# A change to a kernel

A Trainium2 kernel in raw Bass. Each change is traced through the code before it is run; then its result is given, and at the end why.

## The inputs

From the reference program:

~~~python
D_MODEL = 1024
BATCH = 1
SEQ = 512
DEPTH = 2
HEAD_DIM = 128
N_Q_HEADS = D_MODEL // HEAD_DIM
N_KV_HEADS = N_Q_HEADS // 4
W_ATT = N_Q_HEADS * HEAD_DIM
W_KV = N_KV_HEADS * HEAD_DIM
W_SC = D_MODEL
SC_WIDTH = 3
W_CF = D_MODEL
CF_WIDTH = 31
GRID_W = 64
Q_BLOCK = 128
ROPE_THETA = 10000.0
RMS_EPS = 1e-6
LN_EPS = 1e-5
SPLITS = (W_SC, W_SC, W_SC, W_SC,
          W_ATT, W_KV, W_KV, W_ATT,
          W_CF, W_CF, W_CF,
          D_MODEL, D_MODEL, D_MODEL)
P_IN = sum(SPLITS)
kernel_name = "hybrid_conv_gqa_conformer_encoder"
_drawn_inputs = setup_inputs
def setup_inputs(seed: int = 0) -> dict:
    key = jax.random.key(seed)
    ks = jax.random.split(key, 16)
    f32 = jnp.float32
    L, D = DEPTH, D_MODEL
    def nrm(k, shape, scale):
        return jax.random.normal(k, shape, f32) * scale
    return {
        "x": nrm(ks[0], (BATCH, SEQ, D), 1.0),
        "norm_pre": 1.0 + nrm(ks[1], (L, D), 0.05),
        "norm_post": 1.0 + nrm(ks[2], (L, D), 0.05),
        "w_in": nrm(ks[3], (L, D, P_IN), D ** -0.5),
        "conv_a_w": nrm(ks[4], (L, SC_WIDTH, W_SC), SC_WIDTH ** -0.5),
        "q_norm": 1.0 + nrm(ks[5], (L, HEAD_DIM), 0.05),
        "k_norm": 1.0 + nrm(ks[6], (L, HEAD_DIM), 0.05),
        "conv_c_w": nrm(ks[7], (L, CF_WIDTH, W_CF), CF_WIDTH ** -0.5),
        "conv_c_b": nrm(ks[8], (L, W_CF), 0.02),
        "ln_c_g": 1.0 + nrm(ks[9], (L, W_CF), 0.05),
        "ln_c_b": nrm(ks[10], (L, W_CF), 0.02),
        "w_out_a": nrm(ks[11], (L, W_SC, D), W_SC ** -0.5),
        "w_out_b": nrm(ks[12], (L, W_ATT, D), W_ATT ** -0.5),
        "w_out_c": nrm(ks[13], (L, W_CF, D), W_CF ** -0.5),
        "w_o": nrm(ks[14], (L, D, D), D ** -0.5),
    }
def setup_inputs(seed=0):
    import zlib
    import numpy as np
    out = dict(_drawn_inputs(seed))
    spreads = {}
    factors = {'q_norm': 8.0, 'k_norm': 8.0, 'ln_c_b': 4.606}
    for name, (base, spread) in spreads.items():
        noise = np.random.default_rng([zlib.crc32(name.encode()), seed]).standard_normal(out[name].shape)
        drawn = base * np.exp(spread * noise) if base else spread * noise
        out[name] = __import__('jax').numpy.asarray(drawn.astype(out[name].dtype))
    for name, factor in factors.items():
        out[name] = (out[name] * factor).astype(out[name].dtype)
    return out
~~~

## The kernel

This version passes the check below. Parts that the changes do not touch are left out, as marked.

~~~python
from contextlib import ExitStack
import numpy as np
import concourse.bass as bass
from concourse import mybir
from concourse.alu_op_type import AluOpType as ALU
F32 = mybir.dt.float32
F32R = mybir.dt.float32r
ACT = mybir.ActivationFunctionType
AX_X = mybir.AxisListType.X
P = 128
D = 1024
SEQ = 512
DEPTH = 2
KC = D // P
TB = SEQ // P
HEADS = KC
KV_HEADS = 2
GROUP = HEADS // KV_HEADS
TAPS_A, TAPS_C = 3, 31
# ... lines 20 to 27 left out
UT = len(UNIT_TILES)
GROUP_SLABS = 2 + GROUP * UT
GROUP_USES = TB + GROUP * UT
SLAB_A = KV_HEADS * GROUP_SLABS
USE_A = KV_HEADS * GROUP_USES
SLAB_B, USE_B = SLAB_A + 2 * KC, USE_A + 2 * KC
SLAB_G, USE_G = SLAB_B + 2 * KC, USE_B + 2 * KC
SLAB_C, USE_C = SLAB_G + KC, USE_G + KC
SLAB_O, USE_O = SLAB_C + 2 * KC, USE_C + 2 * KC
HALVES = 2
LAYER_SLABS = SLAB_O + 2
OWN_O = (0, 1, 4, 5, 6, 7)
O_ORDER = ((0, 0), (1, 0), (0, 1), (1, 1), (2, 0), (2, 1), (3, 0), (3, 1))
LAYER_USES = USE_O + len(O_ORDER)
BANKS = 4
LAYER_TURNS = LAYER_USES // BANKS
# ... lines 44 to 57 left out
    for gate, out in (("m_a", "w_out_a"), ("m_b", "w_out_b")):
# ... lines 59 to 66 left out
def encoder_kernel(nc, x, slabs, o_slabs, params, pre_gain, post_gain, ident, rot, cos, sin, residual, out):
    with ExitStack() as ctx:
        def sb(name, shape, dt=F32, where=ctx):
            return where.enter_context(nc.sbuf_tensor(name, shape, dt))
        def sem(name):
            return ctx.enter_context(nc.semaphore(name))
# ... lines 73 to 79 left out
        p2_hi, p2_lo = sb("p2_hi", [P, KC, SEQ], F32R), sb("p2_lo", [P, KC, SEQ], F32R)
        cc = sb("cc", [P, KC + 1, SEQ])
        c_sum = cc[:, 0, :]
        xres = cc[:, 1:KC + 1, :].rearrange("p (t a) n -> p t (a n)", t=TB)
        raw = sb("raw", [P, 2, KC, P])
        w_hi, w_lo = sb("w_hi", [P, 2, KC, P], F32R), sb("w_lo", [P, 2, KC, P], F32R)
        with ExitStack() as attention_time:
            k_hi, k_lo = (sb(n, [P, SEQ], F32R, attention_time) for n in ("k_hi", "k_lo"))
            v_hi, v_lo = (sb(n, [P, TB, P], F32R, attention_time) for n in ("v_hi", "v_lo"))
            probs = sb("probs", [P, TB, SEQ], F32, attention_time)
            pt_hi, pt_lo = (sb(n, [P, 2, SEQ], F32R, attention_time) for n in ("pt_hi", "pt_lo"))
            with ExitStack() as rotation_time:
                g_hi, g_lo = (sb(n, [P, SEQ], F32R, rotation_time) for n in ("g_hi", "g_lo"))
                r_hi, r_lo = (sb(n, [P, SEQ], F32R, rotation_time) for n in ("r_hi", "r_lo"))
            last_hi, last_lo = (sb(n, [P, KC, P], F32R, attention_time) for n in ("last_hi", "last_lo"))
            rope1, rope2 = (sb(n, [P, SEQ], F32, attention_time) for n in ("rope1", "rope2"))
        k_raw = probs[:, 0, :].rearrange("p (t n) -> p t n", t=TB)
        k_junk = probs[:, 1, 0:P]
        first_hi, first_lo = (a[:].rearrange("p a (b n) -> p (a b) n", n=P) for a in (pt_hi, pt_lo))
        with ExitStack() as y_time:
            y = sb("y", [P, KC, SEQ], F32, y_time)
            sq = sb("sq", [P, 2, SEQ], F32, y_time)
            o_hi = sb("o_hi", [P, 2, KC, P], F32R, y_time)
            with ExitStack() as raw_time:
                o_raw = sb("o_raw", [P, 2, KC, P], F32, raw_time)
# ... lines 105 to 117 left out
        upad = sb("upad", [P, SEQ + 2 * PAD_C])
        axpad = sb("axpad", [P, SEQ + 2 * PAD_A])
        gpre = sb("gpre", [P, D])
        acc1 = sb("acc1", [P, SEQ])
        gate = sb("gate", [P, SEQ])
        ac_sb = sb("ac_sb", [P, SEQ])
        ca = sb("ca", [P, 2, SEQ])
        val = sb("val", [P, SEQ])
        bval = sb("bval", [P, SEQ])
        par = sb("par", [P, PC_N])
        ctap, atap, cbias = sb("ctap", [P, TAPS_C]), sb("atap", [P, TAPS_A]), sb("cbias", [P, 1])
        ident_sb, rot_r = sb("ident_sb", [P, P]), sb("rot_r", [P, P], F32R)
        mean_w = sb("mean_w", [P, P])
        ones = sb("ones", [P, 1])
        ln_eps = sb("ln_eps", [P, 1])
# ... lines 133 to 139 left out
        bank = [ctx.enter_context(nc.psum_tensor(f"bank{i}", [P, SEQ], F32)) for i in range(BANKS)]
        ps_s, ps_t, ps_o, ps_c = (ctx.enter_context(nc.psum_tensor(n, [P, SEQ], F32)) for n in ("ps_s", "ps_t", "ps_o", "ps_c"))
# ... lines 142 to 148 left out
        mm_done, ring_used = sem("mm_done"), sem("ring_used")
        taken = [sem(f"taken{i}") for i in range(BANKS)]
        setup = sem("setup")
        rot_ready, par_ld, taps_ready = sem("rot_ready"), sem("par_ld"), sem("taps_ready")
        x_ready, x_sq, x_ms, x_r, xn_ready, x_tr, h_hi_ready, h_lo_ready = (
            sem(n) for n in ("x_ready", "x_sq", "x_ms", "x_r", "xn_ready", "x_tr", "h_hi_ready", "h_lo_ready"))
# ... lines 155 to 161 left out
        b_tanh, b_val, b_hi, b_lo = (sem(n) for n in ("b_tanh", "b_val", "b_hi", "b_lo"))
# ... lines 163 to 165 left out
        m_tanh, m_val, y_ready, y_hi, y_lo = (sem(n) for n in ("m_tanh", "m_val", "y_ready", "y_hi", "y_lo"))
        ln_mean, ln_xc, ln_sq, ln_sum, ln_var, ln_sd, ln_r = (
            sem(n) for n in ("ln_mean", "ln_xc", "ln_sq", "ln_sum", "ln_var", "ln_sd", "ln_r"))
        n_z, n_n, n_t, n_s, g_t, n_v, n_hi, n_lo = (
            sem(n) for n in ("n_z", "n_n", "n_t", "n_s", "g_t", "n_v", "n_hi", "n_lo"))
# ... lines 171 to 173 left out
        def taken_at(turns, b):
            return turns + b // BANKS + 2
        block = ctx.enter_context(nc.Block())
        @block.sync
        def _(sp):
# ... lines 179 to 189 left out
        def _(pool):
            pool.memset(ones[:], 1.0).then_inc(setup, 1)
            pool.memset(mean_w[:], 1.0 / D).then_inc(setup, 1)
            pool.memset(half_neg[:], -0.5).then_inc(setup, 1)
            pool.memset(ln_eps[:], LN_EPS).then_inc(setup, 1)
# ... lines 195 to 197 left out
            pool.memset(rs[:, 1:2], 0.0).then_inc(mm_done, 2)
            pool.memset(rs[:, 2:3], 0.0).then_inc(c_ready, 1)
            for b in range(BANKS):
                pool.memset(mx[:, b:b + 1], 0.0).then_inc(taken[b], 1)
# ... lines 202 to 204 left out
            def lo(base, s, hi_part=None, to=None):
                if to is None:
                    hi_part, to = w_hi[:, s % 2], w_lo[:, s % 2]
                pool.wait_ge(hi_ready, base + s + 1)
                pool.tensor_tensor(to, raw[:, s % 2], hi_part.bitcast(F32), ALU.subtract)\
                    .then_inc(lo_ready, 1)
            def power(ready, value, out, ms, done):
                pool.wait_ge(ready, value)
# ... lines 213 to 220 left out
            with pool.Fori(0, DEPTH) as l:
                x_power(l, 3)
                def group(g):
                    lo(l * LAYER_SLABS + g * GROUP_SLABS + 2, 0, first_hi, first_lo)
                    power(k_ms, l * KV_HEADS + g + 1, rk[:], ms_k[:], k_r)
                    lo(l * LAYER_SLABS + g * GROUP_SLABS + 2, 1)
                    with pool.Fori(0, GROUP) as i:
                        base = l * LAYER_SLABS + g * GROUP_SLABS + i * UT + 2
                        u = l * HEADS + g * GROUP + i
# ... lines 230 to 236 stand in the diff
                    group(g)
                def stage_slabs(first, n):
                    with pool.Fori(0, n // 2) as j:
                        for s in range(2):
                            lo(l * LAYER_SLABS + first + j * 2, s)
                def own_slab(n):
                    pool.wait_ge(o_hi_ready, l * len(OWN_O) + n + 1)
                    pool.tensor_tensor(own_lo[n], own_raw[n], own_hi[n].bitcast(F32), ALU.subtract)\
# ... lines 245 to 253 stand in the diff
                    power(o_ms, l * TB + t + 1, ro[:, t:t + 1], ms_o[:, t:t + 1], o_r)
                o_power(0)
                o_power(1)
                x_power(l + 1, 0)
# ... lines 258 to 260 left out
                lo((l + 1) * LAYER_SLABS, 0)
                lo((l + 1) * LAYER_SLABS, 1)
                o_power(3)
        @block.scalar
        def _(act):
# ... lines 266 to 274 left out
            def split(base, s, to=None):
                act.wait_ge(slab_ld[s % 2], base * 8 + (s // 2 + 1) * 16)
                act.activation(w_hi[:, s % 2] if to is None else to, raw[:, s % 2], ACT.Copy).then_inc(hi_ready, 1)
            def hi(base, s, use, to=None):
                act.wait_ge(mm_done, use + (s - 1))
                split(base, s, to)
            def x_squares(n, t, ready=None):
                act.wait_ge(*(ready or (x_ready, n * TB + t + 1)))
                act.activation(junk[:], xres[:, t, :], ACT.Square, accum_out=ss_x[:, t:t + 1]).then_inc(x_sq, 1)
            def h_parts(n, t):
                for half in range(2):
                    bank_t = (ps_t, ps_s)[half][:].rearrange("p (c n) -> p c n", c=KC // 2)
# ... lines 287 to 289 left out
            x_squares(0, 0, (xr_ld[0], 16))
            split(0, 0)
            act.wait_ge(x_sq, 1)
            x_squares(0, 1, (xr_ld[1], 16))
            split(0, 1)
            h_parts(0, 0)
            act.wait_ge(x_sq, 2)
            x_squares(0, 2, (xr_ld[2], 16))
            h_parts(0, 1)
            with act.Fori(0, DEPTH) as l:
                def group(g, first_group):
                    base = l * LAYER_SLABS + g * GROUP_SLABS
# ... lines 302 to 310 stand in the diff
                        act.activation(k_junk, bank[t][:, 0:P], ACT.Square, accum_out=ss_k[:, t:t + 1])\
                            .then_inc(k_sq, 1)
                        act.activation(v_hi[:, t, :], bank[t][:, P:2 * P], ACT.Copy).then_inc(v_hi_ready, 1)
# ... lines 314 to 321 stand in the diff
                    if first_group:
                        act.wait_ge(par_ld, l * 16 + 16)
                    def unit(i, first):
                        base = l * LAYER_SLABS + g * GROUP_SLABS + i * UT + 2
                        use = l * LAYER_USES + g * GROUP_USES + i * UT + TB + 2
                        turns = l * LAYER_TURNS + g * (GROUP_USES // BANKS) + i * (UT // BANKS) + 1
# ... lines 328 to 330 left out
                        def exps(t):
                            act.wait_ge(s_nb, u * TB + t + 1)
                            act.activation(probs[:, t, :], ps_s[:], ACT.Exp, bias=nb[:, t:t + 1],
                                           scale=srq[:, t:t + 1], accum_out=rs[:, t:t + 1]).then_inc(s_exp, 1)
# ... lines 335 to 339 left out
                        if first:
                            act.wait_ge(k_tr, kg + 1)
                            act.activation(g_hi[:], ps_t[:], ACT.Copy, scale=par[:, PC_GK:PC_GK + 1]).then_inc(g_hi_ready, 1)
                        hi(base, 2, use)
                        if first:
                            act.wait_ge(roped, rope)
                            act.activation(k_hi[:], rope1[:], ACT.Copy).then_inc(r_hi_ready, 1)
                        act.activation(g_hi[:], bank[0][:], ACT.Copy, scale=par[:, PC_GQ:PC_GQ + 1]).then_inc(g_hi_ready, 1)
                        if first:
                            hi(base, 3, use)
                        act.activation(val[:], bank[0][:], ACT.Square).then_inc(q_sq, 1)
                        if not first:
                            hi(base, 3, use)
                        act.activation(ac_sb[:], bank[1][:], ACT.Copy).then_inc(taken[1], 1)
                        act.wait_ge(roped, rope + 1)
                        act.activation(r_hi[:], rope1[:], ACT.Copy).then_inc(r_hi_ready, 1)
                        hi(base, 4, use)
                        exps(0)
# ... lines 358 to 365 stand in the diff
                        pt_part(1)
                        act.wait_ge(taken[0], taken_at(turns, 4))
                        act.activation(gate[:], bank[1][:], ACT.Tanh, scale=0.5).then_inc(b_tanh, 1)
                        act.wait_ge(a_val, u + 1)
                        act.activation(p1_hi[:, j, :], val[:], ACT.Copy, scale=0.5).then_inc(a_hi, 1)
                        pt_part(2)
                        hi(base, 8, use)
                        act.wait_ge(taken[1], taken_at(turns, 5))
                        act.activation(gate[:], bank[2][:], ACT.Tanh, scale=0.5).then_inc(taken[2], 1)
                        pt_part(3)
                        hi(base, 9, use - 1)
                        act.wait_ge(b_val, u + 1)
                        act.activation(p2_hi[:, j, :], bval[:], ACT.Copy, scale=0.5).then_inc(b_hi, 1)
                    unit(0, True)
                    with act.Fori(1, GROUP) as i:
                        unit(i, False)
# ... lines 382 to 401 stand in the diff
                def load_own(n):
                    act.dma_start(own_raw[n], o_slabs[l, n]).then_inc(o_ld[n], 16)
                def split_own(n):
                    act.wait_ge(o_ld[n], l * 16 + 16)
# ... lines 406 to 437 stand in the diff
                    load_own(n)
                use = l * LAYER_USES + USE_O + 2
                def o_squares(n, x_before):
                    t, half = O_ORDER[n]
                    act.wait_ge(mm_done, use + n + 1)
                    act.wait_ge(x_sq, l * TB + x_before)
                    if n:
                        act.wait_ge(o_sq, l * len(O_ORDER) + n)
                    act.activation(junk[:, 0:SEQ], bank[(2 * t + half) % BANKS][:], ACT.Square,
                                   accum_out=ss_o[:, t, half:half + 1]).then_inc(o_sq, 1)
                def next_squares(t, o_before):
                    act.wait_ge(o_sq, l * len(O_ORDER) + o_before)
                    act.wait_ge(x_sq, (l + 1) * TB + t)
                    x_squares(l + 1, t)
                split_own(2)
                split_own(3)
                o_squares(0, TB)
                split_own(4)
                o_squares(1, TB)
                split_own(5)
# ... lines 458 to 473 left out
        def _(pe):
# ... lines 475 to 480 left out
            def half_tile(slab, s, turns, b, act_hi, act_lo, part, ready=None, slab_hi=None, slab_lo=None):
# ... lines 482 to 484 left out
                if part == 0:
                    pe.wait_ge(lo_ready, slab + s + 3)
                    pe.wait_ge(taken[b % BANKS], free_at(turns, b))
                if ready:
                    pe.wait_ge(*ready)
# ... lines 490 to 492 left out
                if part == 1:
                    mm.then_inc(mm_done, 1)
            def tile(slab, s, turns, b, act_hi=h_hi, act_lo=h_lo):
                half_tile(slab, s, turns, b, act_hi, act_lo, 0)
                half_tile(slab, s, turns, b, act_hi, act_lo, 1)
            def turn_x(n, t):
                pe.wait_ge(xn_ready, n * TB + t + 1)
                for half in range(2):
                    to = (ps_t, ps_s)[half]
# ... lines 502 to 509 left out
            with pe.Fori(0, DEPTH) as l:
                def group(g, first_group):
                    kg = l * KV_HEADS + g
                    base = l * LAYER_SLABS + g * GROUP_SLABS
                    turns = l * LAYER_TURNS + g * (GROUP_USES // BANKS)
                    pe.wait_ge(lo_ready, base + 1 + 3)
                    for t in range(TB):
                        if first_group:
                            pe.wait_ge(h_lo_ready, l * 2 * TB + 2 * (t + 1))
                        pe.wait_ge(taken[t], free_at(turns, t))
# ... lines 520 to 531 left out
                    def unit(i, first):
                        base = l * LAYER_SLABS + g * GROUP_SLABS + i * UT + 2
                        turns = l * LAYER_TURNS + g * (GROUP_USES // BANKS) + i * (UT // BANKS) + 1
# ... lines 535 to 539 left out
                        def scores(t):
# ... lines 541 to 546 left out
                            product(ps_s[:], 0, r_hi[:, ts], r_lo[:, ts], k_hi[:], k_lo[:], True, True).then_inc(s_done, 1)
# ... lines 548 to 588 left out
                        if first:
                            part(5, 0)
                        for b in range(TB):
                            if not first:
# ... lines 593 to 598 left out
                        if not first:
# ... lines 600 to 602 left out
                        if first:
                            pv(TB - 1)
                    unit(0, True)
                    with pe.Fori(1, GROUP) as i:
                        unit(i, False)
# ... lines 608 to 615 stand in the diff
                            tile(base, 2 * s, turns, 2 * s)
                            half_tile(base, 2 * s + 1, turns, 2 * s + 1, in_hi, in_lo, 0, (ready, value - KC // 2))
                            half_tile(base, 2 * s + 1, turns, 2 * s + 1, in_hi, in_lo, 1, (ready, value))
# ... lines 619 to 630 stand in the diff
                def o_product(t, pair, chunks=range(KC), first_time=False, starts=(0, 2), done=mm_done):
                    b = 2 * t + pair // 2
                    to = bank[b % BANKS][:, pair % 2 * 2 * P:(pair % 2 + 1) * 2 * P]
                    ts = slice(t * P, (t + 1) * P)
                    pair_hi, pair_lo = o_pairs[pair]
                    if chunks[0] == 0:
                        if pair == 1:
                            pe.wait_ge(lo_ready, (l + 1) * LAYER_SLABS + 2)
                        else:
                            pe.wait_ge(o_lo_ready, l * len(OWN_O) + (2 if pair == 0 else 2 * pair))
                        if pair in starts:
                            pe.wait_ge(taken[b % BANKS], free_at(turns, b))
                    for k in chunks:
                        if first_time:
                            pe.wait_ge(y_lo, l * KC + k + 1)
                        mm = product(to, k, p2_hi[:, k, ts], p2_lo[:, k, ts], pair_hi[:, :, k, :], pair_lo[:, :, k, :],
# ... lines 647 to 660 left out
                pe.wait_ge(taken[2], free_at(turns, 6))
# ... lines 662 to 667 left out
        def _(dve):
            dve.wait_ge(setup, 6)
            def minus(out, full, scale, hi_part, done):
                return dve.scalar_tensor_tensor(out, full, scale, hi_part.bitcast(F32), ALU.mult, ALU.subtract)\
                    .then_inc(done, 1)
            def conv_c(n, chunk, turns):
                first = n * TAPS_C
                dve.tensor_scalar(ctap[:], par[:, PC_C:PC_C + (KC + 1) * TAPS_C]
                                  .rearrange("p (c t) -> p c t", t=TAPS_C)[:, chunk, :], 0.5, None, ALU.mult)\
                    .then_inc(taps_ready, 1)
                dve.tensor_scalar(cbias[:], par[:, bass.ds(chunk + PC_BIAS, 1)], 1.0, None, ALU.mult)\
                    .then_inc(taps_ready, 1)
                for m in range(TAPS_C):
                    source = upad[:, m:m + SEQ]
                    w = ctap[:, m:m + 1]
                    if m == 0:
                        dve.wait_ge(taken[BANKS - 1], free_at(turns, 0))
                        dve.wait_ge(taps_ready, n * 2 + 2)
                        dve.wait_ge(c_ready, n + 1)
                        dve.tensor_scalar(ps_c[:], source, w, cbias[:], ALU.mult, ALU.add).then_inc(c_step, 1)
                    elif m == 1:
                        dve.tensor_scalar(acc1[:], source, w, None, ALU.mult).then_inc(c_step, 1)
                    else:
                        to = (ps_c if m % 2 == 0 else acc1)[:]
                        dve.wait_ge(c_step, first + m - 1)
                        dve.scalar_tensor_tensor(to, source, w, to, ALU.mult, ALU.add).then_inc(c_step, 1)
                    yield
                dve.wait_ge(c_step, first + TAPS_C)
                dve.tensor_tensor(cc[:, chunk, :], ps_c[:], acc1[:], ALU.add).then_inc(c_ready, 1)
                dve.wait_ge(c_ready, n + 2)
                dve.tensor_tensor(c_sum, c_sum, cc[:, chunk, :], ALU.add).then_inc(c_summed, 1)
            def normed(n, t):
                dve.wait_ge(x_sq, n * TB + t + 1)
                dve.tensor_scalar(ms_x[:, t:t + 1], ss_x[:, t:t + 1], 1.0 / D, RMS_EPS, ALU.mult, ALU.add).then_inc(x_ms, 1)
                if t == 0:
                    dve.wait_ge(pre_ld, n * 16 + 16)
                dve.wait_ge(x_r, n * TB + t + 1)
                if t >= 2:
                    dve.wait_ge(x_tr, n * 2 * TB + 2 * (t - 1))
                dve.scalar_tensor_tensor(xn[t % 2][:], xres[:, t, :], rx[:, t:t + 1], gpre[:], ALU.mult, ALU.mult)\
                    .then_inc(xn_ready, 1)
            def h_rests(n, t):
                for half in range(2):
                    bank_t = (ps_t, ps_s)[half][:].rearrange("p (c n) -> p c n", c=KC // 2)
                    dve.wait_ge(h_hi_ready, n * 2 * TB + 2 * t + half + 1)
                    dve.tensor_tensor(h_lo[:, half * 4:half * 4 + 4, t * P:(t + 1) * P], bank_t,
                                      h_hi[:, half * 4:half * 4 + 4, t * P:(t + 1) * P].bitcast(F32), ALU.subtract)\
                        .then_inc(h_lo_ready, 1)
            normed(0, 0)
            normed(0, 1)
            h_rests(0, 0)
            normed(0, 2)
            h_rests(0, 1)
            dve.wait_ge(xr_ld[TB - 1], 16)
            dve.memset(ri[:, 0:1], 0.0).then_inc(x_ready, TB)
            with dve.Fori(0, DEPTH) as l:
# ... lines 724 to 731 stand in the diff
                        dve.tensor_tensor(v_lo[:, t, :], bank[t][:, P:2 * P], v_hi[:, t, :].bitcast(F32), ALU.subtract)\
# ... lines 733 to 738 stand in the diff
                    dve.wait_ge(k_r, kg + 1)
                    dve.wait_ge(k_copied, kg * TB + TB)
                    for t in range(TB):
                        k_scaled = dve.tensor_scalar(k_raw[:, t, :], k_raw[:, t, :], rk[:, t:t + 1], None, ALU.mult)
                    k_scaled.then_inc(k_norm, 1)
                    def rope(source, gain, n, squared, done):
# ... lines 745 to 748 left out
                        minus(g_lo[:], source, gain, g_hi[:], g_lo_ready)
                        dve.scalar_tensor_tensor(rope1[:], source, gain, cos_sb[:], ALU.mult, ALU.mult).then_inc(done, 1)
                    def rope_end(n, one, value, lo_to, hi_to):
                        dve.wait_ge(rot_done, n)
                        dve.tensor_tensor(rope2[:], ps_t[:], sin_sb[:], ALU.mult).then_inc(rope2_ready, 1)
                        dve.wait_ge(rope2_ready, n)
                        dve.wait_ge(one, value)
                        dve.tensor_tensor(rope1[:], rope1[:], rope2[:], ALU.add).then_inc(roped, 1)
                        dve.wait_ge(r_hi_ready, n)
                        dve.wait_ge(roped, n)
                        dve.tensor_tensor(lo_to[:], rope1[:], hi_to[:].bitcast(F32), ALU.subtract).then_inc(r_lo_ready, 1)
                    def unit(i, first):
                        use = l * LAYER_USES + g * GROUP_USES + i * UT + TB + 2
                        turns = l * LAYER_TURNS + g * (GROUP_USES // BANKS) + i * (UT // BANKS) + 1
# ... lines 763 to 765 left out
                        conv = conv_c(l * (KC + 1) + j, j, turns)
# ... lines 767 to 771 left out
                        def softmax_max(t):
                            dve.wait_ge(s_done, u * TB + t + 1)
                            dve.tensor_reduce(mx[:, t:t + 1], ps_s[:], AX_X, ALU.max).then_inc(s_max, 1)
                            if t == 0:
                                dve.wait_ge(q_r, u + 1)
                                dve.tensor_scalar(srq[:], rq[:], SCALE, None, ALU.mult).then_inc(q_sr, 1)
# ... lines 778 to 781 left out
                        def softmax_end(t):
                            dve.wait_ge(s_exp, u * TB + t + 1)
                            dve.reciprocal(ri[:, t:t + 1], rs[:, t:t + 1]).then_inc(s_ri, 1)
                            dve.wait_ge(s_ri, u * TB + t + 1)
                            dve.tensor_scalar(probs[:, t, :], probs[:, t, :], ri[:, t:t + 1], None, ALU.mult).then_inc(p_ready, 1)
# ... lines 787 to 799 left out
                        dve.tensor_scalar(ms_q[:], ps_s[:, 0:TB], 1.0 / P, RMS_EPS, ALU.mult, ALU.add).then_inc(q_ms, 1)
# ... lines 801 to 807 left out
                        dve.wait_ge(mm_done, use + 3)
                        dve.wait_ge(taken[1], taken_at(turns, 1))
                        dve.tensor_tensor(axpad[:, PAD_A:PAD_A + SEQ], bank[2][:], ac_sb[:], ALU.mult)\
                            .then_inc(taken[2], 1)
# ... lines 812 to 815 left out
                        dve.wait_ge(taken[2], taken_at(turns, 2))
                        dve.wait_ge(a_conv, u * 4 + 1)
                        dve.tensor_scalar(ca[:, 0, :], axpad[:, 0:SEQ], atap[:, 0:1], None, ALU.mult).then_inc(a_conv, 1)
# ... lines 819 to 821 left out
                        for m in (1, 2):
                            dve.wait_ge(a_conv, u * 4 + m + 1)
                            dve.scalar_tensor_tensor(ca[:, 0, :], axpad[:, m:m + SEQ], atap[:, m:m + 1], ca[:, 0, :],
                                                     ALU.mult, ALU.add).then_inc(a_conv, 1)
# ... lines 826 to 828 left out
                        dve.wait_ge(mm_done, use + 4)
                        dve.wait_ge(a_conv, u * 4 + 4)
                        dve.tensor_tensor(ca[:, 0, :], ca[:, 0, :], bank[3][:], ALU.mult)\
                            .then_inc(taken[3], 1)
# ... lines 833 to 837 left out
                        dve.scalar_tensor_tensor(ca[:, 1, :], gate[:], 1.0, bank[0][:], ALU.add, ALU.mult)\
                            .then_inc(taken[0], 1)
                        taps(1)
                        pt_rest(1)
                        dve.wait_ge(taken[0], taken_at(turns, 4))
                        dve.wait_ge(taken[3], taken_at(turns, 3))
                        dve.tensor_tensor(val[:], ca[:, 0, :], ca[:, 1, :], ALU.mult).then_inc(a_val, 1)
# ... lines 845 to 847 left out
                        minus(p1_lo[:, j, :], val[:], 0.5, p1_hi[:, j, :], a_lo)
                        dve.wait_ge(b_tanh, u + 1)
                        dve.scalar_tensor_tensor(ca[:, 1, :], gate[:], 1.0, bank[1][:], ALU.add, ALU.mult)\
                            .then_inc(taken[1], 1)
                        taps(3)
                        pt_rest(3)
                        taps(TAPS_C)
                        dve.wait_ge(pv_done, u * TB + TB)
                        dve.wait_ge(taken[1], taken_at(turns, 5))
                        dve.tensor_tensor(bval[:], ps_o[:], ca[:, 1, :], ALU.mult).then_inc(b_val, 1)
                        dve.wait_ge(b_hi, u + 1)
                        minus(p2_lo[:, j, :], bval[:], 0.5, p2_hi[:, j, :], b_lo)
                        dve.wait_ge(taken[2], taken_at(turns, 6))
                        dve.wait_ge(mm_done, use + 8)
                        dve.scalar_tensor_tensor(upad[:, PAD_C:PAD_C + SEQ], gate[:], 1.0, bank[3][:], ALU.add, ALU.mult)\
                            .then_inc(taken[3], 1)
                    unit(0, True)
                    with dve.Fori(1, GROUP) as i:
                        unit(i, False)
# ... lines 867 to 927 stand in the diff
                    dve.wait_ge(n_s, n + 1)
                    dve.wait_ge(taken[c % BANKS], taken_at(l * LAYER_TURNS + USE_G // BANKS, c))
                    dve.tensor_tensor(bval[:], val[:], ca[:, 0, :], ALU.mult).then_inc(n_v, 1)
# ... lines 931 to 937 stand in the diff
                        .then_inc(o_half, 1)
                def finished(t):
                    n = l * TB + t + 1
                    dve.wait_ge(o_sq, l * len(O_ORDER) + O_ORDER.index((t, 1)) + 1)
                    dve.wait_ge(o_half, n)
                    dve.tensor_scalar(ms_o[:, t:t + 1], ss_o[:, t, 1:2], 1.0 / D, half_ms[:, t:t + 1], ALU.mult, ALU.add)\
# ... lines 944 to 948 left out
                    for half in range(HALVES):
                        b = 2 * t + half
                        cols = slice(half * SEQ, (half + 1) * SEQ)
                        dve.scalar_tensor_tensor(yo[:, t % 2, cols], bank[b % BANKS][:], ro[:, t:t + 1], gpost[:, cols],
                                                 ALU.mult, ALU.mult).then_inc(taken[b % BANKS], 1)
                    for half in range(HALVES):
                        b = 2 * t + half
                        dve.wait_ge(taken[b % BANKS], taken_at(l * LAYER_TURNS + USE_O // BANKS, b))
                    dve.tensor_tensor(xres[:, t, :], xres[:, t, :], yo[:, t % 2, :], ALU.add).then_inc(x_ready, 1)
# ... lines 958 to 1021 left out
~~~

## The check

Each version is built for the chip and then run in the instruction-level simulator with its race detector on. The run must end, and the outputs must be finite and agree with the reference within bounds. A version can fail by a data race, a semaphore race, a deadlock, NaN or inf, wrong values, a read of memory that it has not written, or a refusal by the build. The simulator fills memory that was never written with NaN and refuses most reads of bytes that still belong to an earlier tile.

## Change 1, to the kernel above

~~~diff
--- before.py
+++ after.py
@@ -230,7 +230,7 @@
                         for s in range(2, UT + 2):
                             own = (last_hi[:], last_lo[:]) if s == UT - 1 else ()
                             lo(base, s, *own)
-                            if s == 2:
+                            if s == 3:
                                 power(q_ms, u + 1, rq[:], ms_q[:], q_r)
                 group(0)
                 with pool.Fori(1, KV_HEADS) as g:
@@ -245,9 +245,9 @@
                         .then_inc(o_lo_ready, 1)
                 stage_slabs(SLAB_A + 2, SLAB_G + 2 - SLAB_A)
                 own_slab(0)
-                stage_slabs(SLAB_G + 4, 4)
+                stage_slabs(SLAB_G + 4, 2)
                 own_slab(1)
-                stage_slabs(SLAB_G + 8, SLAB_O + 2 - (SLAB_G + 8))
+                stage_slabs(SLAB_G + 6, SLAB_O + 2 - (SLAB_G + 6))
                 for n in range(2, len(OWN_O)):
                     own_slab(n)
                 def o_power(t):
@@ -302,9 +302,6 @@
                     use = l * LAYER_USES + g * GROUP_USES + 2
                     kg = l * KV_HEADS + g
                     for t in range(TB):
-                        if first_group and t == 0:
-                            act.wait_ge(x_sq, l * TB + 3)
-                            x_squares(l, 3)
                         act.wait_ge(mm_done, use + t + 1)
                         if t:
                             act.wait_ge(k_sq, kg * TB + t)
@@ -314,8 +311,13 @@
                         if first_group:
                             if t in (0, 2):
                                 h_parts(l, 2 + t // 2)
+                            if t == 0:
+                                act.wait_ge(x_sq, l * TB + 3)
+                                x_squares(l, 3)
                             act.dma_start(residual[t * P:(t + 1) * P, :], xres[:, t, :]).then_inc(saved, 16)
                         if t == 1:
+                            if first_group:
+                                act.wait_ge(x_sq, (l + 1) * TB)
                             split(base + 2, 0, first_hi)
                         if t == TB - 1:
                             split(base + 2, 1)
@@ -358,8 +360,11 @@
                         exps(1)
                         hi(base, 5, use)
                         exps(2)
-                        exps(3)
+                        if not first:
+                            exps(3)
                         hi(base, 6, use)
+                        if first:
+                            exps(3)
                         act.activation(gate[:], bank[0][:], ACT.Tanh, scale=0.5).then_inc(a_tanh, 1)
                         pt_part(0)
                         hi(base, 7, use, last_hi[:])
@@ -382,20 +387,24 @@
                 group(0, True)
                 with act.Fori(1, KV_HEADS) as g:
                     group(g, False)
-                def gates(stage_slab, stage_use, squares=False, reload=False):
+                def gate_step(stage_slab, stage_use, jj, s, squares=False):
+                    base = l * LAYER_SLABS + stage_slab + jj * 4
+                    use = l * LAYER_USES + stage_use + jj * 4 + 2
+                    turns = l * LAYER_TURNS + stage_use // BANKS + jj
+                    hi(base, 2 * s + 2, use)
+                    act.wait_ge(taken[(2 * s + 3) % BANKS], taken_at(turns, 2 * s - 1))
+                    act.activation(gate[:], bank[2 * s][:], ACT.Tanh, scale=0.5).then_inc(taken[2 * s], 1)
+                    if squares:
+                        c = jj * 4 + 2 * s
+                        act.wait_ge(ln_sum, l * (KC + 1) + c + 1)
+                        for i in range(2):
+                            act.wait_ge(ln_xc, l * KC + c + i + 1)
+                            act.activation(sq[:, i, :], cc[:, c + i + 1, :], ACT.Square).then_inc(ln_sq, 1)
+                    hi(base, 2 * s + 3, use)
+                def gates(stage_slab, stage_use, reload=False):
                     with act.Fori(0, KC // 2) as jj:
-                        base = l * LAYER_SLABS + stage_slab + jj * 4
-                        use = l * LAYER_USES + stage_use + jj * 4 + 2
-                        turns = l * LAYER_TURNS + stage_use // BANKS + jj
                         for s in range(2):
-                            hi(base, 2 * s + 2, use)
-                            act.wait_ge(taken[(2 * s + 3) % BANKS], taken_at(turns, 2 * s - 1))
-                            act.activation(gate[:], bank[2 * s][:], ACT.Tanh, scale=0.5).then_inc(taken[2 * s], 1)
-                            if squares:
-                                act.wait_ge(ln_xc, l * KC + jj * 2 + s + 1)
-                                act.wait_ge(ln_sum, l * (KC + 1) + jj * 2 + 1)
-                                act.activation(sq[:, s, :], cc[:, jj * 2 + s + 1, :], ACT.Square).then_inc(ln_sq, 1)
-                            hi(base, 2 * s + 3, use)
+                            gate_step(stage_slab, stage_use, jj, s)
                         if reload:
                             act.dma_start(xres[:, jj, :], residual.rearrange("(t p) n -> t p n", p=P)[jj]).then_inc(back_ld, 16)
                 gates(SLAB_A, USE_A)
@@ -406,32 +415,30 @@
                     act.activation(own_hi[n], own_raw[n], ACT.Copy).then_inc(o_hi_ready, 1)
                 act.dma_start(gpost[:], post_gain[l].broadcast_to((P, D))).then_inc(post_ld, 16)
                 load_own(0)
-                gates(SLAB_B, USE_B, True)
+                for jj in range(KC // 2):
+                    if jj == 3:
+                        act.wait_ge(ln_var, l + 1)
+                        act.activation(val[:], ps_s[:], ACT.Sqrt, bias=ln_eps[:]).then_inc(ln_sd, 1)
+                    for s in range(2):
+                        gate_step(SLAB_B, USE_B, jj, s, squares=jj < 2)
                 load_own(1)
                 act.dma_start(gpre[:], pre_gain[l + 1].broadcast_to((P, D))).then_inc(pre_ld, 16)
                 base = l * LAYER_SLABS + SLAB_G
                 use = l * LAYER_USES + USE_G + 2
-                hi(base, 2, use)
-                act.wait_ge(ln_var, l + 1)
-                act.activation(val[:], ps_s[:], ACT.Sqrt, bias=ln_eps[:]).then_inc(ln_sd, 1)
-                hi(base, 3, use)
-                split_own(0)
                 for c in range(KC):
                     n = l * KC + c
                     act.wait_ge(n_n, n + 1)
                     if c:
                         act.wait_ge(n_s, n)
                     act.activation(ac_sb[:], cc[:, c + 1, :], ACT.Tanh, scale=0.5).then_inc(n_t, 1)
-                    act.wait_ge(mm_done, use + c + 1)
+                    hi(base, c + 2, use)
                     if c:
                         act.wait_ge(taken[(c - 1) % BANKS], taken_at(l * LAYER_TURNS + USE_G // BANKS, c - 1))
                     act.activation(gate[:], bank[c % BANKS][:], ACT.Tanh, scale=0.5).then_inc(g_t, 1)
                     act.wait_ge(n_v, n + 1)
                     act.activation(p1_hi[:, c, :], bval[:], ACT.Copy, scale=0.25).then_inc(n_hi, 1)
-                    if c + 4 < KC + 2:
-                        hi(base, c + 4, use)
-                    if c == 3:
-                        split_own(1)
+                    if c in (1, 3):
+                        split_own(c // 2)
                 act.dma_start(par[:], params[l + 1]).then_inc(par_ld, 16)
                 gates(SLAB_C, USE_C, reload=True)
                 for n in range(2, len(OWN_O)):
@@ -608,8 +615,8 @@
                 group(0, True)
                 with pe.Fori(1, KV_HEADS) as g:
                     group(g, False)
-                def projection(slab_at, use_at, ready, value, in_hi, in_lo):
-                    with pe.Fori(0, KC // 2) as jj:
+                def projection(slab_at, use_at, ready, value, in_hi, in_lo, first=0, end=KC // 2):
+                    with pe.Fori(first, end) as jj:
                         base = l * LAYER_SLABS + slab_at + jj * 4
                         turns = l * LAYER_TURNS + use_at // BANKS + jj
                         for s in range(2):
@@ -619,12 +626,13 @@
                 projection(SLAB_A, USE_A, a_lo, l * KC + KC, p1_hi, p1_lo)
                 pe.wait_ge(c_summed, (l + 1) * (KC + 1))
                 pe.matmul(ps_o[:], mean_w[:], c_sum, start=True, stop=True).then_inc(ln_mean, 1)
-                projection(SLAB_B, USE_B, b_lo, l * KC + KC, p2_hi, p2_lo)
-                for c in range(KC):
-                    tile(l * LAYER_SLABS + SLAB_G, c, l * LAYER_TURNS + USE_G // BANKS, c)
-                    if c == 0:
-                        pe.wait_ge(ln_sum, (l + 1) * (KC + 1))
-                        pe.matmul(ps_s[:], mean_w[:], c_sum, start=True, stop=True).then_inc(ln_var, 1)
+                projection(SLAB_B, USE_B, b_lo, l * KC + KC, p2_hi, p2_lo, 0, 3)
+                pe.wait_ge(ln_sum, (l + 1) * (KC + 1))
+                pe.matmul(ps_s[:], mean_w[:], c_sum, start=True, stop=True).then_inc(ln_var, 1)
+                projection(SLAB_B, USE_B, b_lo, l * KC + KC, p2_hi, p2_lo, 3, 4)
+                with pe.Fori(0, 2) as jj:
+                    for c in range(KC // 2):
+                        tile(l * LAYER_SLABS + SLAB_G + jj * 4, c, l * LAYER_TURNS + USE_G // BANKS + jj, c)
                 projection(SLAB_C, USE_C, n_lo, l * KC + KC, p1_hi, p1_lo)
                 turns = l * LAYER_TURNS + USE_O // BANKS
                 o_pairs = ((o_hi, o_lo), (w_hi, w_lo), (alt_hi[:, 0:2], alt_lo[:, 0:2]), (alt_hi[:, 2:4], alt_lo[:, 2:4]))
@@ -724,8 +732,6 @@
                 def group(g, first_group):
                     kg = l * KV_HEADS + g
                     for t in range(TB):
-                        if first_group and t == 0:
-                            normed(l, 3)
                         dve.wait_ge(v_hi_ready, kg * TB + t + 1)
                         dve.wait_ge(k_sq, kg * TB + t + 1)
                         dve.tensor_copy(k_raw[:, t, :], bank[t][:, 0:P]).then_inc(k_copied, 1)
@@ -733,6 +739,8 @@
                             .then_inc(taken[t], 1)
                         if first_group and t in (0, 2):
                             h_rests(l, 2 + t // 2)
+                            if t == 0:
+                                normed(l, 3)
                     if first_group:
                         dve.wait_ge(const_ld, 2 * 16)
                     dve.tensor_scalar(ms_k[:], ss_k[:], 1.0 / P, RMS_EPS, ALU.mult, ALU.add).then_inc(k_ms, 1)
@@ -867,61 +875,58 @@
                 group(0, True)
                 with dve.Fori(1, KV_HEADS) as g:
                     group(g, False)
-                def merged(use_at, n, conv=None):
-                    def two_chunks(jj):
-                        use = l * LAYER_USES + use_at + jj * 4 + 2
-                        turns = l * LAYER_TURNS + use_at // BANKS + jj
-                        for s in range(2):
-                            j = jj * 2 + s
-                            if n == 1:
-                                dve.tensor_tensor(cc[:, j + 1, :], cc[:, j + 1, :], ps_o[:], ALU.subtract).then_inc(ln_xc, 1)
-                            dve.wait_ge(taken[2 * s], taken_at(turns, 2 * s))
-                            dve.wait_ge(mm_done, use + 2 * s + 2)
-                            to = y[:, j, :] if n == 0 else bval[:]
-                            dve.scalar_tensor_tensor(to, gate[:], 1.0, bank[2 * s + 1][:], ALU.add, ALU.mult)\
-                                .then_inc(taken[2 * s + 1], 1)
-                            if n == 1:
-                                dve.wait_ge(ln_sq, l * KC + jj * 2 + s + 1)
-                                dve.wait_ge(ln_sum, l * (KC + 1) + jj * 2 + s + 1)
-                                dve.tensor_tensor(c_sum, c_sum, sq[:, s, :], ALU.add).then_inc(ln_sum, 1)
-                            if n:
-                                dve.wait_ge(taken[2 * s + 1], taken_at(turns, 2 * s + 1))
-                                dve.tensor_tensor(y[:, j, :], y[:, j, :], bval[:], ALU.add).then_inc(y_ready, 1)
-                                dve.wait_ge(y_ready, l * 2 * KC + (n - 1) * KC + jj * 2 + s + 1)
-                            if n == 2:
-                                dve.tensor_scalar(p2_hi[:, j, :], y[:, j, :], 0.5, None, ALU.mult).then_inc(y_hi, 1)
-                                dve.wait_ge(y_hi, l * KC + jj * 2 + s + 1)
-                                minus(p2_lo[:, j, :], y[:, j, :], 0.5, p2_hi[:, j, :], y_lo)
-                            for _ in range(TAPS_C // (KC // 2) + 1 if conv else 0):
-                                next(conv, None)
-                    if conv:
-                        for jj in range(KC // 2):
-                            two_chunks(jj)
-                    else:
-                        with dve.Fori(0, KC // 2) as jj:
-                            two_chunks(jj)
-                merged(USE_A, 0, conv_c(l * (KC + 1) + KC, KC, l * LAYER_TURNS + USE_A // BANKS))
-                dve.wait_ge(ln_mean, l + 1)
-                dve.memset(c_sum, 0.0).then_inc(ln_sum, 1)
-                merged(USE_B, 1)
-                dve.wait_ge(ln_sd, l + 1)
-                dve.reciprocal(acc1[:], val[:]).then_inc(ln_r, 1)
-                dve.wait_ge(ln_r, l + 1)
-                dve.wait_ge(ln_xc, l * KC + KC)
+                def merge_step(use_at, n, jj, s, squares=False):
+                    use = l * LAYER_USES + use_at + jj * 4 + 2
+                    turns = l * LAYER_TURNS + use_at // BANKS + jj
+                    j = jj * 2 + s
+                    if squares:
+                        c = jj * 4 + 2 * s
+                        for i in range(2):
+                            dve.tensor_tensor(cc[:, c + i + 1, :], cc[:, c + i + 1, :], ps_o[:], ALU.subtract).then_inc(ln_xc, 1)
+                        for i in range(2):
+                            dve.wait_ge(ln_sq, l * KC + c + i + 1)
+                            dve.wait_ge(ln_sum, l * (KC + 1) + c + i + 1)
+                            dve.tensor_tensor(c_sum, c_sum, sq[:, i, :], ALU.add).then_inc(ln_sum, 1)
+                    dve.wait_ge(taken[2 * s], taken_at(turns, 2 * s))
+                    dve.wait_ge(mm_done, use + 2 * s + 2)
+                    to = y[:, j, :] if n == 0 else bval[:]
+                    dve.scalar_tensor_tensor(to, gate[:], 1.0, bank[2 * s + 1][:], ALU.add, ALU.mult)\
+                        .then_inc(taken[2 * s + 1], 1)
+                    if n:
+                        dve.wait_ge(taken[2 * s + 1], taken_at(turns, 2 * s + 1))
+                        dve.tensor_tensor(y[:, j, :], y[:, j, :], bval[:], ALU.add).then_inc(y_ready, 1)
+                        dve.wait_ge(y_ready, l * 2 * KC + (n - 1) * KC + jj * 2 + s + 1)
+                    if n == 2:
+                        dve.tensor_scalar(p2_hi[:, j, :], y[:, j, :], 0.5, None, ALU.mult).then_inc(y_hi, 1)
+                        dve.wait_ge(y_hi, l * KC + jj * 2 + s + 1)
+                        minus(p2_lo[:, j, :], y[:, j, :], 0.5, p2_hi[:, j, :], y_lo)
                 def layer_normed(c):
                     n = l * KC + c
                     dve.tensor_tensor(cc[:, c + 1, :], cc[:, c + 1, :], acc1[:], ALU.mult).then_inc(n_z, 1)
                     dve.wait_ge(n_z, n + 1)
                     dve.tensor_scalar(cc[:, c + 1, :], cc[:, c + 1, :], par[:, PC_LNG + c:PC_LNG + c + 1],
                                       par[:, PC_LNB + c:PC_LNB + c + 1], ALU.mult, ALU.add).then_inc(n_n, 1)
-                layer_normed(0)
+                conv = conv_c(l * (KC + 1) + KC, KC, l * LAYER_TURNS + USE_A // BANKS)
+                for j in range(KC):
+                    merge_step(USE_A, 0, j // 2, j % 2)
+                    for _ in range(TAPS_C // (KC // 2) + 1):
+                        next(conv, None)
+                dve.wait_ge(ln_mean, l + 1)
+                dve.memset(c_sum, 0.0).then_inc(ln_sum, 1)
+                for j in range(KC):
+                    if j == 6:
+                        dve.wait_ge(ln_sd, l + 1)
+                        dve.reciprocal(acc1[:], val[:]).then_inc(ln_r, 1)
+                        dve.wait_ge(ln_r, l + 1)
+                    if j >= 6:
+                        for c in range(j % 2 * 4, j % 2 * 4 + 4):
+                            layer_normed(c)
+                    merge_step(USE_B, 1, j // 2, j % 2, squares=j < 4)
                 for c in range(KC):
                     n = l * KC + c
                     dve.wait_ge(n_n, n + 1)
                     dve.wait_ge(n_t, n + 1)
                     dve.scalar_tensor_tensor(ca[:, 0, :], ac_sb[:], 1.0, cc[:, c + 1, :], ALU.add, ALU.mult).then_inc(n_s, 1)
-                    if c + 1 < KC:
-                        layer_normed(c + 1)
                     dve.wait_ge(g_t, n + 1)
                     dve.scalar_tensor_tensor(val[:], gate[:], 1.0, bank[c % BANKS][:], ALU.add, ALU.mult)\
                         .then_inc(taken[c % BANKS], 1)
@@ -931,7 +936,9 @@
                     dve.wait_ge(n_hi, n + 1)
                     dve.wait_ge(n_v, n + 1)
                     minus(p1_lo[:, c, :], bval[:], 0.25, p1_hi[:, c, :], n_lo)
-                merged(USE_C, 2)
+                with dve.Fori(0, KC // 2) as jj:
+                    for s in range(2):
+                        merge_step(USE_C, 2, jj, s)
                 def half_square(t):
                     dve.wait_ge(o_sq, l * len(O_ORDER) + O_ORDER.index((t, 0)) + 1)
                     dve.tensor_scalar(half_ms[:, t:t + 1], ss_o[:, t, 0:1], 1.0 / D, RMS_EPS, ALU.mult, ALU.add)\
~~~

### Trace

1. Inventory, in diff order.
- Pool `unit`: `power(q_ms...)` after `lo(base,3)`; `rq`, `ms_q`, `q_r`.
- Pool stage C-norm: `own_slab(1)` two slabs earlier; `o_hi_ready`, `o_lo_ready`.
- Scalar `group`: `x_squares(l,3)` after `h_parts(l,2)`; new wait on `x_sq` at t=1; `junk`, `ss_x`.
- Scalar `unit`: in the first unit `exps(3)` after `hi(base,6)`; `probs`, `ps_s`, `rs`.
- Scalar `gates` becomes `gate_step`; squares in pairs during jj 0 and 1 of stage B; Sqrt at jj 3; `gate`, `sq`, `ln_sq`, `val`, `ln_sd`.
- Scalar normalisation loop: one `hi(base,c+2,use)` per chunk; `split_own` at c 1 and 3; `gate`, `ac_sb`.
- PE: `projection` split at jj 3, `ln_var` matmul between; G tiles in a loop.
- Vector: `normed(l,3)` after `h_rests(l,2)`; `merge_step`; all `layer_normed` calls moved into j 6 and 7 of stage B; `cc`, `c_sum`, `acc1`, `n_n`.

2. Pool `power(q_ms, u+1, ...)` at s=3. Can `lo(base,3)` wait on `q_r`? It waits `hi_ready >= base+4`. Scalar issues `hi(base,3,use)` on `mm_done >= use+2`, tiles 0 and 1 only. Squaring of q is next to it and needs only tile 0. `q_r` is first needed by `dve.wait_ge(q_r, u + 1)`, before `exps(0)`, and `hi(base,4)` stands earlier than `exps(0)` on Scalar. In the old order `lo(base,3)` already followed `q_ms`, so the q sum precedes tile 3 on PE. No cycle.

3. Own slabs. Scalar: c=0 splits G+2, c=1 G+3 then own 0, c=2 G+4, c=3 G+5 then own 1, c=7 G+9. Pool: up to SLAB_A+2+(SLAB_G+2-SLAB_A)-1 = G+3, own 0, G+4, G+5, own 1, then G+6 for 8+16+2-6 = 20 slabs, an even count ending at SLAB_O+1. The two orders match.

4. `x_squares(l,3)`. Scalar waits `x_sq >= l*4+3` after `h_parts(l,2)`; Vector's `normed(l,3)` waits `x_sq >= l*4+4` after `h_rests(l,2)`, which needs `h_hi_ready` from that same `h_parts`. The order agrees. The transpose of tile 3 reuses `ps_t` and `ps_s`, which `h_parts(l,2)` must read first, and that comes after the first K/V tile, so tile 0 of PE does not need `xn` 3. The exact PE placement is left out. At t=1 the new wait `(l+1)*TB` is met by Scalar's own earlier increment.

5. `exps(3)` after `hi(base,6)`, first unit only. `hi(base,6)` asks `mm_done >= use+5`, tile 4. Its slab's rest needs `hi(base,4)`, which is earlier. `scores(3)` may need `ps_s` freed by `exps(2)`, also earlier. Whether PE asks for a probability before finishing tile 4 stands in omitted lines 548 to 588; no printed line makes that cycle.

6. Squares in pairs. jj=0, s=0: c=0. Vector subtracts into `cc[1]`, `cc[2]`; Scalar after its Tanh waits `ln_sum >= 9l+1` (the memset), `ln_xc >= 8l+1`, then `8l+2`, and writes `sq[0]`, `sq[1]`. Vector adds on `ln_sq` 1 and 2, giving `ln_sum` 9l+3. Next c=2 waits 9l+3, so `sq` is free. Middle c=4 waits 9l+5; last c=6 waits 9l+7, ending at 9l+9 = (l+1)*(KC+1). The Tanh waits for Vector's previous step only, so Vector waiting on `ln_sq` does not cycle.

7. Variance. PE finishes jj 0..2, waits `ln_sum >= 9(l+1)`, met after Vector's j=3, and writes `ps_s`. Scalar at jj=3 waits `ln_var`; slabs for jj 0..2 reach B+11 and Scalar has split to B+13. Vector j=6 waits `ln_sd`, before its own gate read. No deadlock. The removed wait `ln_xc >= l*KC+KC` is covered: each `ln_sq` follows the matching `ln_xc`, and Vector waited for all eight.

8. G tiles: jj=0, c=0 gives slab G, bank 0; jj=1, c=3 gives slab G+7, bank 3. Slab parity and turn counts equal the old flat numbering (4 tiles per turn). `hi(base,c+2,use)` waits `mm_done >= use+c+1`, equal to the old explicit wait, so the bank is complete before the Tanh.

9. `gate` across the stages. What holds the first Tanh of the normalisation loop behind Vector's last read of `gate` in stage B? That read is j=7: `scalar_tensor_tensor(to, gate[:], 1.0, bank[3][:]...)` with `.then_inc(taken[3])`. The write is `act.activation(gate[:], bank[0][:], ACT.Tanh...)` at c=0, and its wait on `taken[(c-1)%BANKS]` is under `if c:`, so c=0 has none. Formerly `act.wait_ge(n_n, n+1)` did it, since `layer_normed(0)` ran after all of `merged(USE_B,1)`.

10. Now `layer_normed(0)` runs at j=6, ahead of that step's and j=7's gate reads. `n_n >= 8l+1` is met there and says nothing of j=7. Vector at j=7 first runs chunks 4 to 7, eight operations, then waits `taken[2]` and reads `gate`.

11. Could another wait close it? Scalar's chain after writing `gate` for j=7: `hi(base,5,use)` on `mm_done` use+4 (B's last tile), DMA issues, `n_n`, `ac_sb`, then `hi(base,2,use)` on G tile 0. The B tile in bank 3 needs `taken[3]` of jj=2, not jj=3. G tile 0 needs `lo_ready` for slab G and bank 0 free; bank 0's release at jj=3 is Scalar's own `.then_inc(taken[2 * s], 1)` with s=0. Slab loads and Pool `lo` follow PE and Scalar. DMA waits on `o_ld` come later, at c=1. The last wait on Vector in this stretch is `taken[1]` before the j=7 Tanh, which covers j=6's read only. Nothing printed orders j=7's read before c=0's write. The Trainium skill's overview says engines run in parallel and synchronise only through semaphores, and that unsynchronised access to the same memory is a real hazard.

12. Remaining places. `ac_sb` at c=0: its earlier readers lie in the units, past. For c>=1 `taken[c-1]` and `n_s` guard `gate` and `ac_sb`. `val`: the Sqrt result is read by `reciprocal`, and the `ln_r` wait precedes Vector's next write. `acc1`: the convolution's last read is followed by a `c_ready` wait. Operands keep legal engines and PSUM stays off Pool.

13. Weighing: the count changes agree and no deadlock appears. The one fault is the unordered pair on `gate`, DVE read at j=7 against ACT write at c=0, present on every layer by absence of a wait. In time G tile 0 probably takes long enough that values survive, so the race detector rather than wrong numbers is the likely first report. Forecast: a data race on `gate`.

Verdict before the run: it fails with a data race (chance of passing: 8 in 100).

### Result

The version failed with a data race.

~~~text
RaceCondition: Single-core race (core 0)
WRITE(gate) without proper synchronization with prior op READ(gate) which is DVE instruction #745, but this WRITE is only synchronized with DVE instructions through #735.
Prior Instruction I-6079 : DVE TensorScalarPtr wait:S[mm_done]>=R[DVE_tmp_6076] out=[dt.float32@bval_set:[[512, 128], [1, 512]]] in=[dt.float32@gate_set:[[512, 128], [1, 512]], 1, dt.float32@bank3_set:[[512, 128], [1, 512]]] op0=AluOpType.add reverse0=False op1=AluOpType.mult reverse1=False apply_transpose=False is_tensor_scalar_addr=False is_scalar_tensor_tensor=True is_tensor_tensor_scan=False negate_second_output=False  update:S[taken3]++1
Current Instruction I-1312 : ACT Activation out=[dt.float32@gate_set:[[512, 128], [1, 512]]] in=[dt.float32@bank0_set:[[512, 128], [1, 512]], 0, 0.5, 0] func=ActivationFunctionType.Tanh  update:S[g_t]++1
~~~

## Trying a fix

Steps 9 to 11 found it. READ #745 is the j=7 `scalar_tensor_tensor` on `bank3`, releasing `taken3`; the WRITE is the c=0 Tanh releasing `g_t`. Counting back, #735 fits j=6's read, known through `taken[1]`. The c=0 Tanh needs `taken[3]`.

~~~diff
--- before.py
+++ after.py
@@ -433,6 +433,5 @@
                     act.activation(ac_sb[:], cc[:, c + 1, :], ACT.Tanh, scale=0.5).then_inc(n_t, 1)
                     hi(base, c + 2, use)
-                    if c:
-                        act.wait_ge(taken[(c - 1) % BANKS], taken_at(l * LAYER_TURNS + USE_G // BANKS, c - 1))
+                    act.wait_ge(taken[(c - 1) % BANKS], taken_at(l * LAYER_TURNS + USE_G // BANKS, c - 1))
                     act.activation(gate[:], bank[c % BANKS][:], ACT.Tanh, scale=0.5).then_inc(g_t, 1)
                     act.wait_ge(n_v, n + 1)
~~~

At c=0 the wait becomes `taken[3]` at `turns - 1 + 2`, the release by j=7, the form `gate_step` uses for s=0. Vector reaches j=7's read without needing this Tanh, so no cycle appears, and the next `taken[3]` release, at c=3, is ordered after the wait. The other printed `gate` writes have such a wait. The remaining risk is a second fault around left-out lines, such as the moved `exps(3)`. Chance of passing: 86 in 100.

The patched version failed with a data race.

~~~text
RaceCondition: Single-core race (core 0)
WRITE(probs) without proper synchronization with prior op READ(yo) which is DVE instruction #840, but this WRITE is only synchronized with DVE instructions through #834.
Prior Instruction I-6360 : DVE TensorTensor wait:S[taken3]>=R[DVE_tmp_6330] out=[dt.float32@cc_set+3584:[[4608, 128], [1, 1024]]] in=[dt.float32@cc_set+3584:[[4608, 128], [1, 1024]], dt.float32@yo_set+1024:[[2048, 128], [1, 1024]]] op=AluOpType.add  update:S[x_ready]++1
Current Instruction I-435 : ACT Activation wait:S[mm_done]>=R[Activation_tmp_432] out=[dt.float32@probs_set+512:[[2048, 128], [1, 128]], dt.float32@ss_k_set:[[4, 128], [1, 1]]] in=[dt.float32@bank0_set:[[512, 128], [1, 128]], 0, 1, 0] func=ActivationFunctionType.Square  update:S[k_sq]++1
~~~

### A second try, on top of the first

The `gate` race is gone; a second fault that it hid now shows. The prior READ, DVE #840, is `finished(3)` adding `yo[:, 1, :]` into `xres[:, 3, :]` and raising `x_ready`. The WRITE is Scalar's first `k_junk` Square in the next layer, into `probs[:, 1, 0:P]`, known to be ordered only through #834. The message shows `yo` and `probs` sharing bytes. Before the change, `x_squares(l, 3)` stood ahead of that Square, and its default wait, `x_ready >= l * TB + 4`, covered the read. Change 1 moved the call, and with it the wait, behind the Square; `mm_done` says nothing of `finished(3)`. A repair can restore only that wait before the first group's tile loop, and leave the squares where they were moved.

~~~diff
--- before.py
+++ after.py
@@ -302,4 +302,6 @@
                     use = l * LAYER_USES + g * GROUP_USES + 2
                     kg = l * KV_HEADS + g
+                    if first_group:
+                        act.wait_ge(x_ready, l * TB + TB)
                     for t in range(TB):
                         act.wait_ge(mm_done, use + t + 1)
~~~

`x_ready` reaches `l * TB + TB` through the opening memset for layer 0 and `finished(3)` of the previous layer afterwards, so the Square follows the `yo` read. Scalar held this same wait at this place before the change, and neither release needs the moved squares, so no deadlock should follow. The moved `normed(l, 3)` still waits on `x_sq`. The risk left is another order that change 1 dropped, in the second layer or at a left-out line. Chance of passing: 85 in 100.

The patched version passed the check.

The passing run confirms both waits together. The first was also run without the second, and there the `gate` pair was no longer reported; the second was not run without the first, and the patched version was not run on a chip. The patch cures both races by real order. The second wait takes back one overlap, but that overlap was the race itself: the first access behind the wait is the Square that must follow `finished(3)`. "The other printed `gate` writes have such a wait" is false: the Tanh raising `a_tanh` has no such `taken` wait; other waits earlier in its unit order it, such as the one on `roped`, which Vector raises and whose count `rope` is set in a left-out line.

## Why change 1 failed

The deciding rule, from the overview of the Trainium skill, is that engines run in parallel and only semaphores order them; unsynchronised access to one memory is a real hazard. Before the change, `layer_normed(0)` followed all of `merged(USE_B, 1)`, so `n_n` ordered the `gate` pair.

The second fault adds a rule on shared bytes: a wait placed for one instruction also orders the instructions that follow it on that engine after the work that its count covers, whatever tensors they touch. Moving the wait later takes that order from the accesses it used to precede, unless another wait gives it.

A chip is exposed to both; whether values would change there is not run.

The trace in hindsight. The forecast of a data race on `gate` was right. Steps 9 to 11 decided it: the skipped wait at c=0, `n_n` met early, no other chain to j=7's read. Step 11 has one false phrase, "The last wait on Vector in this stretch is `taken[1]`": `n_n` is waited later, as the same step lists; `taken[1]` is the one that reaches furthest into Vector's order. That leaves the finding intact.

Step 13's "The one fault" is false: the run after the first patch showed a second race. Step 4 asked whether the moved squares could deadlock and where `ps_t` and `ps_s` are reused, but not what their `x_ready` wait had protected. The declaration of `yo` is left out, so only the message shows that it shares bytes with `probs`.

Step 5 rested on omitted lines; so did step 4's PE placement and step 11's slab-load remark. The patched version keeps those edits, so no cycle there stops the simulator. Step 13's surviving values are a guess, not run.

To carry over. When work that signals or waits on a semaphore is moved on its engine, list what else that signal or wait ordered, here the reuse of `gate` across a stage boundary and of the bytes of `yo` across layers, and check the first trip of a loop whose buffer wait sits under `if c:`.
